# A change to a kernel

A Trainium2 kernel in Tile. Each change is traced through the code before it is run; then its result is given, and at the end why.

## The inputs

From the reference program:

~~~python
D_MODEL = 1024
BATCH = 1
SEQ = 256
DEPTH = 2
GRID_W = 64
CTX_LEN = 256
HEAD_DIM = 64
A_HEADS = (D_MODEL // HEAD_DIM) // 2
A_KV_HEADS = 2
A_WIDTH = A_HEADS * HEAD_DIM
B_HEADS = (D_MODEL // HEAD_DIM) // 2
B_WIDTH = B_HEADS * HEAD_DIM
DECAY_LORA = 64
ICLR_LORA = 64
GATE_LORA = 128
C_HEADS = D_MODEL // HEAD_DIM
C_KV_HEADS = 4
C_WIDTH = C_HEADS * HEAD_DIM
WINDOW = 128
Q_BLOCK = 128
D_FF = 2816
N_MOD = 9
ROPE_THETA = 10000.0
EPS = 1e-6
GN_EPS = 64e-5
NEG_BIG = -1e30
A_COLS = A_WIDTH + 2 * A_KV_HEADS * HEAD_DIM
A_SPLITS = (A_WIDTH, A_WIDTH + A_KV_HEADS * HEAD_DIM)
RWKV_COLS = 3 * B_WIDTH + 2 * DECAY_LORA + 2 * ICLR_LORA + GATE_LORA
RWKV_SPLITS = (B_WIDTH, 2 * B_WIDTH, 3 * B_WIDTH, 3 * B_WIDTH + 2 * DECAY_LORA,
               3 * B_WIDTH + 2 * DECAY_LORA + 2 * ICLR_LORA)
EVEN_COLS = A_COLS + RWKV_COLS
ODD_COLS = C_WIDTH + 2 * C_KV_HEADS * HEAD_DIM
ODD_SPLITS = (C_WIDTH, C_WIDTH + C_KV_HEADS * HEAD_DIM)
ATTN_QBLOCK = 128
def setup_inputs(seed=0):
    out = dict(first_inputs(seed))
    for name, value in second_inputs(seed + 1).items():
        if name != "x":
            out[name + "_2"] = value
    return out
def setup_inputs(seed=0):
    import zlib
    import numpy as np
    out = dict(_drawn_inputs(seed))
    spreads = {}
    factors = {'q_gain': 8.0,
     'k_gain': 8.0,
     'rwkv_w2': 4.206,
     'rwkv_k_k': 6.811,
     'rwkv_k_a': 4.948,
     'rwkv_gn_w': 8.0,
     'rwkv_gn_b': 8.0,
     'sink': 8.0,
     'l0_norm_2': 5.519,
     'l0_b_mod_2': 3.897,
     'l0_mla_q_norm_2': 8.0,
     'l0_mla_w_uq_2': 4.408,
     'l0_mla_kv_norm_2': 8.0,
     'l0_mlstm_conv_b_2': 64.0,
     'l0_mlstm_b_i_2': 63.922,
     'l0_mlstm_norm_2': 6.803,
     'l1_norm_2': 3.949,
     'l1_b_mod_2': 4.035,
     'l1_gla_norm_2': 8.0,
     'l1_na_rpb_2': 8.0}
    for name, (base, spread) in spreads.items():
        noise = np.random.default_rng([zlib.crc32(name.encode()), seed]).standard_normal(out[name].shape)
        drawn = base * np.exp(spread * noise) if base else spread * noise
        out[name] = __import__('jax').numpy.asarray(drawn.astype(out[name].dtype))
    for name, factor in factors.items():
        out[name] = (out[name] * factor).astype(out[name].dtype)
    return out
~~~

## The kernel

This version passes the check below. Parts that the changes do not touch are left out, as marked.

~~~python
from contextlib import ExitStack
import numpy as np
import concourse.bass as bass
import concourse.tile as tile
from concourse import mybir
F32 = mybir.dt.float32
F32R = mybir.dt.float32r
AF = mybir.ActivationFunctionType
ALU = mybir.AluOpType
AX = mybir.AxisListType
PSUM = bass.MemoryType.PSUM
D = 1024
# ... lines 13 to 16 left out
LAT = slice(0, 256)
CTX = slice(256, 512)
BOTH = slice(0, 512)
def weave(*gens):
    gens = [g if isinstance(g, tuple) else (g, 1) for g in gens]
    while gens:
        for g in list(gens):
            for _ in range(g[1]):
                try:
                    next(g[0])
                except StopIteration:
                    gens.remove(g)
                    break
# ... lines 30 to 34 left out
class Net:
# ... lines 36 to 43 left out
        self.hp = p("h", 1)
# ... lines 45 to 48 left out
    def setup(self):
        nc = self.nc
        self.par = {}
        small, at = self.load(self.const, "small"), 0
# ... lines 53 to 63 left out
        self.one = self.const.tile([128, 1], F32, name="one")
        nc.gpsimd.memset(self.one, 1.0)
        self.ident = self.par["ident"]
# ... lines 67 to 74 left out
        for k, src in (("a", "c_a"), ("b", "c_b")):
# ... lines 76 to 83 left out
        self.par[name] = t
# ... lines 85 to 98 left out
    def wload(self, w, r0, kt, c0, n):
        nc = self.nc
        _, raw = self.wraw(w[r0:r0 + kt * 128, c0:c0 + n].rearrange("(k p) n -> p k n", p=128), kt, n)
# ... lines 102 to 111 left out
    def proj(self, h, w, c0, ncols, n, done, r0=0, kt=KD, tok=slice(0, 512)):
        hi, lo = h
        step = 1024 // kt // 128 * 128
        for b in range(0, ncols, step):
            nb = min(step, ncols - b)
# ... lines 117 to 128 left out
        for s, _ in segs:
# ... lines 130 to 134 left out
    def proj_t(self, h, w, c0, ncols, toks, done, kt=KD):
# ... lines 136 to 138 left out
        for k0 in range(0, kt, step):
            wh, wl = self.wload(w, k0 * 128, step, c0, ncols)
            for t in toks:
                if k0 == 0:
                    q[t] = self.psa.tile([128, 512], F32, tag="a", name="ps_pt")
                sl = slice(t * 128, t * 128 + 128)
# ... lines 145 to 148 left out
    def mod_steps(self, name, w, fixes, gain=None):
# ... lines 150 to 152 left out
        for g in range((nch_all + 3) // 4):
# ... lines 154 to 191 left out
            sl = slice(g * 16, g * 16 + 4 * nch)
# ... lines 193 to 212 left out
        for _ in range(n):
# ... lines 214 to 223 left out
    def rstd(self, src, ngroups, ones, ntok, eps, dst, psp=None, scale=1.0):
# ... lines 225 to 230 left out
        nc.scalar.activation(dst, v, AF.Sqrt, bias=eps, scale=scale)
# ... lines 232 to 234 left out
    def stats(self, X, seg, bank=None):
        nc, pool = self.nc, self.normp
        bank = bank or (lambda name: self.psn.tile([128, 512], F32, tag="n", name=name))
# ... lines 238 to 252 left out
    def ahead(self, seg, bank=None):
# ... lines 254 to 289 left out
    def second(self, mod):
# ... lines 291 to 319 left out
        rs = [p.tile([128, 256], F32, tag=f"nacc{z}", name="nrs") for z in range(2)]
# ... lines 321 to 323 left out
        nc.vector.tensor_tensor(gg, g, self.M["s0"][:, 0, 8:16], ALU.mult)
# ... lines 325 to 329 left out
    def residual(self, ps, m, name, j, segs, X=None):
        X = self.X if X is None else X
# ... lines 332 to 334 left out
    def ffn(self, l, f, name, j, segs, ticks, before=lambda: None, tail=lambda: None):
# ... lines 336 to 338 left out
        with ExitStack() as es:
# ... lines 340 to 359 left out
            for half, pairs in enumerate((range(0, 6), range(6, 11))):
# ... lines 361 to 377 left out
                rest = 4 if two and half else 0
                wide = 8 // (nk - 8)
                side = {}
                def blocks(m):
                    r = pairs[0] * 256
                    if m % wide == 0:
                        side[0] = self.wload(w_out, r + 1024, nk - 8, m * 128, wide * 128)
                    c = slice(m % wide * 128, m % wide * 128 + 128)
# ... lines 386 to 391 left out
                for m in range(8 - rest):
                    b = blocks(m)
                    product(*b, slice(0, n))
# ... lines 395 to 406 left out
    def even_mixer(self, segs, ring):
        nc, tc = self.nc, self.tc
        w = self.i["even_w_in"]
        with ExitStack() as es:
# ... lines 411 to 416 left out
            for name in ("em_par", "em_lora", "em_mask"):
# ... lines 418 to 422 left out
            rt = T("rt", [128, 4, 512])
            qt = [T(f"q{m}", [128, 512]) for m in range(4)]
            lg = T("lg", [128, 512])
            c0 = T("c0", [128, 15])
            nc.vector.tensor_tensor(c0, mu[:, 0], mu[:, 1], ALU.add)
# ... lines 428 to 434 stand in the diff
            lora = [T(f"lora{j}", [128, 512]) for j in range(2)] + [lg]
            ka, kb = T("ka", [128, 512]), T("kb", [128, 512])
            va = T("va", [128, 4, 128])
            def shift(j, ps, out):
                v = lambda t: t.rearrange("p (s t) -> p s t", s=2)
# ... lines 440 to 442 left out
            with e2:
                pp = e2.enter_context(tc.tile_pool(name="emp", bufs=1))
# ... lines 445 to 451 left out
                def done_k(m, ps):
# ... lines 453 to 455 left out
                    self.rstd(sq, 2, self.par["head"], 512, self.eps[:, 0:1], kkr[:, m])
                def done_qk(dst, gain):
                    def f(m, ps):
                        d = dst[m]
                        sq = pp.tile([128, 512], F32, tag="t", name="qsq", bufs=2)
                        nc.scalar.activation(sq, ps, AF.Square)
                        r = pp.tile([128, 4, 2], F32, tag="qr", name="qr", bufs=2)
                        self.rstd(sq, 2, self.par["head64"], 512, self.eps[:, 0:1], r)
                        raw = pp.tile([128, 512], F32, tag="t2", name="qraw", bufs=2)
                        nc.scalar.activation(raw, ps, AF.Copy, scale=gain)
                        rb = self.psx.tile([128, 512], F32, tag="x", name="ps_qr")
                        self.bcast_heads(pp, rb, r)
                        nc.vector.tensor_tensor(d, raw, rb, ALU.mult)
                        self.rope1(d[:, :256], LAT)
                    return f
                def done_v(m, ps):
                    raw = pp.tile([128, 512], F32, tag="t2", name="vraw", bufs=2)
                    nc.scalar.copy(raw, ps)
                    tr = self.psx.tile([128, 512], F32, tag="x", name="ps_vt")
                    for t in range(4):
                        nc.tensor.transpose(tr[:, t * 128:(t + 1) * 128], raw[:, t * 128:(t + 1) * 128], self.ident)
                    nc.vector.tensor_copy(va.rearrange("p t f -> p (t f)"), tr)
# ... lines 478 to 483 left out
                self.proj(h, w, 768, 512, 512, lambda m, ps: shift(m, ps, rt[:, m]))
                self.proj(h, w, 1792, 512, 512, lambda m, ps: shift(8 + m, ps, vt[:, m]))
# ... lines 486 to 488 left out
            def out(e3, pb):
                parts = []
                def place(k):
                    if k % 4 == 0:
                        parts.append([pool.tile([128, 4, 512], F32R, tag=tag, name=f"o{n}", bufs=b)
                                      for n, pool, tag, b in (("h", front, "kt" if k else "vt", 1), ("l", pb, "AR", 2))])
# ... lines 495 to 504 left out
    def attend(self, p, pss, pst, pso, heads, q0s, n, q, k, v, scale, out, pre=None, sink=None, ahead=2, reverse=False, ring=True):
# ... lines 506 to 508 left out
        E, PT = {}, {}
        def scores(u):
# ... lines 511 to 524 left out
            if sink is not None:
# ... lines 526 to 529 left out
            E[u] = e
        def turn(u, i):
            m, par, b = u
            e = E.pop(u)
# ... lines 534 to 536 left out
            tr = pst.tile([128, 512], F32, tag="t", name="ps_ptr")
            for j in range(nk):
                nc.tensor.transpose(tr[:, j * 128:(j + 1) * 128], e[:, j * 128:(j + 1) * 128], self.ident)
            src = tr[:, :n].rearrange("p (k q) -> p k q", k=nk)
            src = src[:, :, ::-1] if reverse else src
            nc.scalar.copy(PT[m, par][:, :nk, b * 128:(b + 1) * 128], src)
        def values(m):
            o = pso.tile([128, 512], F32, tag="o", name="ps_o")
            for j in range(nk):
                for par in range(2):
                    nc.tensor.matmul(o[64 * par:64 * par + 64, :nq], v(2 * m + par, j), PT[m, par][:, j, :nq],
                                     start=j == 0, stop=j == nk - 1, tile_position=(0, 64 * par))
            out(m, o[:, :nq])
        per = 2 * len(q0s)
# ... lines 551 to 563 left out
    def global_attention(self, p, pss, pst, pso, qt, ka, kb, va):
        nc = self.nc
        rows = lambda h: slice(64 * (h % 2), 64 * (h % 2) + 64)
        for st, n0, nk in ((0, 0, 4), (1, 256, 2)):
            yield from self.attend(
                p, pss, pst, pso, range(4), (st * 256, st * 256 + 128), nk * 128,
# ... lines 570 to 572 left out
                lambda m, o: nc.vector.tensor_copy(qt[m][:, st * 256:st * 256 + 256], o), ring=False)
    def rwkv(self, es, er, front, rt, kt, vt, lora, kkr, E, attention, out):
        nc, tc = self.nc, self.tc
        pr, lw, mk = self.par["em_par"], self.par["em_lora"], self.par["em_mask"]
        w0 = pr[:, 32:40].rearrange("p (d m) -> p d m", d=2)
        a0 = pr[:, 40:48].rearrange("p (d m) -> p d m", d=2)
        k_k, k_a, r_k, gn_w, gn_b = (pr[:, 48 + 4 * z:52 + 4 * z] for z in range(5))
        w2, a2, g2 = lw[:, 0], lw[:, 1], lw[:, 2]
        mgm = mk[:, 0:128].rearrange("p (d t) -> p d t", d=2)
        lev = mk[:, 128:320].rearrange("p (l d t) -> p l d t", l=3, d=2)
        eye = mk[:, 320:352]
# ... lines 584 to 594 stand in the diff
            half0 = pf.tile([128, 16], F32, name="half0")
            half = pf.tile([128, 1], F32, name="half")
            nc.gpsimd.memset(half, 0.5)
            nc.vector.tensor_scalar(half0, pr[:, 32:48], 0.5, None, ALU.mult)
            ka1 = pf.tile([128, 8], F32, name="ka1")
# ... lines 600 to 603 left out
            nc.gpsimd.memset(c3(reset)[:, :, 0:1], 0.0)
            nc.gpsimd.memset(EC[:, :, :, 0:1], 1.0)
            for m in range(4):
# ... lines 607 to 611 left out
                nc.vector.scalar_tensor_tensor(rk, rt[:, m], r_k[:, m:m + 1], kt[:, m], ALU.mult, ALU.mult)
                yield
                for d in range(2):
                    step = 1 - 2 * d
                    rows = slice(64 * d, 64 * d + 64)
                    z = [psf.tile([128, 512], F32, tag="f", name="ps_z") for _ in range(2)]
                    nc.tensor.matmul(z[0], w2[rows, m * 128:m * 128 + 128], lora[0][rows], start=True, stop=True)
                    nc.tensor.matmul(z[1], a2[rows, m * 128:m * 128 + 128], lora[1][rows], start=True, stop=True)
                    sg, th, cs, E, Ei = (F(n) for n in ("sg", "th", "cs", "E", "Ei"))
                    j = d * 4 + m
                    nc.scalar.activation(sg, z[0], AF.Tanh, scale=0.5, bias=half0[:, j:j + 1])
                    nc.scalar.activation(th, z[1], AF.Tanh, scale=0.5, bias=half0[:, 8 + j:9 + j])
                    nc.scalar.activation(sg, sg, AF.Identity, scale=0.5, bias=half[:, 0:1])
                    nc.vector.tensor_tensor_scan(cs[:, ::step], reset, sg[:, ::step], 0.0, ALU.mult, ALU.add)
                    nc.scalar.activation(E, cs, AF.Exp, scale=-kap)
# ... lines 627 to 633 stand in the diff
                        nc.gpsimd.tensor_copy(EC[:, d, m, 8:9], e3[:, 15:16, 31])
                        nc.gpsimd.tensor_copy(EC[:, d, m, 9:16], e3[:, 0:7, 31])
                    else:
                        a_, b_, first = slice(0, 31), slice(1, 32), 31
# ... lines 638 to 661 stand in the diff
            weave(attention(e2), features(pf, psf))
        er.close()
        p = es.enter_context(tc.tile_pool(name="rwb", bufs=1))
        psp = es.enter_context(tc.tile_pool(name="psp", bufs=1, space=PSUM))
        psw = ew.enter_context(tc.tile_pool(name="psw", bufs=1, space=PSUM))
# ... lines 667 to 824 stand in the diff
            like = lambda t, v: t.rearrange("p m (a t) -> p m a t", a=v.shape[2])
            banks = list(banks)
            def Q(name):
                banks.append(banks.pop(0))
                return P(banks[-1], name)
            rv, kv = sel(rt), sel(kt)
            gv = sel(lora[2].unsqueeze(1))[:, 0]
            yc = Q("ps_yc")
# ... lines 833 to 838 left out
            self.rstd(flat(sq), 2, self.par["head64"], 512, self.eps[:, 1:2], r, Q)
            yield
            rb = Q("ps_yr")
            self.bcast_heads(p, rb, r, "ysq")
            nc.vector.tensor_tensor(flat(ycs), flat(ycs), rb, ALU.mult)
            b = Q("ps_g2")
# ... lines 845 to 851 left out
                    nc.vector.tensor_scalar(ycs[:, m], ycs[:, m], gn_w[:, m:m + 1], gn_b[:, m:m + 1], ALU.mult, ALU.add)
            nc.vector.tensor_tensor(like(ycs, rv), like(ycs, rv), kv, ALU.add)
            nc.vector.tensor_tensor(rv, like(ycs, rv), like(b.rearrange("p (m t) -> p m t", m=4), rv), ALU.mult)
            yield
# ... lines 856 to 862 stand in the diff
            if J in (4, 5):
                g.append(readout(span(128 * J - 256), "t"))
            weave(*g)
            U = Un
        ew.close()
        self.spare = lambda name: P("t", name)
        g = out(es, p)
        weave(chain(7, U), readout(span(64), "t"), until(g, "late"))
        weave(readout(ends, ("t", "c", "s0", "s1")))
        weave(g)
# ... lines 873 to 882 left out
    def odd_mixer(self, segs):
        nc, tc = self.nc, self.tc
        w = self.i["odd_w_in"]
        with ExitStack() as es:
# ... lines 887 to 902 left out
            with e2:
                pp = e2.enter_context(tc.tile_pool(name="omp", bufs=1))
                h = self.modulated(mod, segs)
                def done_k(m, ps):
                    nc.scalar.copy(ka[m], ps[:, :384])
                    self.rope1(ka[m][:, :128], slice(128, 256))
                    nc.vector.tensor_copy(kb[m][64:128], ka[m][0:64])
                    nc.vector.tensor_copy(kb[m][0:64], ka[m][64:128])
                def done_q(m, ps):
                    nc.scalar.copy(qt[m], ps[:, :256])
# ... lines 913 to 915 left out
                self.proj(h, w, 1024, 256, 384, done_k, tok=slice(128, 512))
                self.proj_t(h, w, 1280, 256, range(1, 4), lambda t, ps: nc.scalar.copy(va[:, t - 1], ps[:, :256]))
# ... lines 918 to 928 left out
    def mla_mlstm(self, segs):
        nc, tc = self.nc, self.tc
        w = self.i["l0_w_in_2"]
        with ExitStack() as es:
            front = p = es.enter_context(tc.tile_pool(name="s0", bufs=1))
# ... lines 934 to 945 left out
            R = lambda tag, n: p.tile([128, n, 512], F32R, tag=tag, name="l" + tag)
# ... lines 947 to 950 left out
            with ExitStack() as e2:
                pp = e2.enter_context(tc.tile_pool(name="s0p", bufs=1))
                self.psum(e2, 5, 1, 0, 2)
                h, finish = self.second(mod)
                S = lambda tag, shape, bufs=1: pp.tile(shape, F32, tag=tag, name=tag, bufs=bufs)
# ... lines 956 to 1072 left out
    def mlstm_gates(self, S, ps, tmp, bias, gt, gT, em, off):
# ... lines 1074 to 1090 left out
        half = (slice(0, 32), slice(32, 64))
        for d in range(2):
            st = 1 - 2 * d
# ... lines 1094 to 1098 left out
        for j in range(4):
            m2 = S("gm_", [64, 1], 2)
            for d in range(2):
                o = self.ORDER[d][j]
                st = 1 - 2 * d
# ... lines 1104 to 1128 left out
        for st, n0, nk in ((1, 256, 2), (0, 0, 4)):
# ... lines 1130 to 1135 left out
    def mlstm(self, es, front, Gl, gT, em, off, mqk, mv, mo, z, gain):
        nc, tc = self.nc, self.tc
        p = es.enter_context(tc.tile_pool(name="ml", bufs=1))
        pss = es.enter_context(tc.tile_pool(name="mls", bufs=2, space=PSUM))
        psg = es.enter_context(tc.tile_pool(name="mlg", bufs=1, space=PSUM))
        psh = es.enter_context(tc.tile_pool(name="mlh", bufs=1, space=PSUM))
        self.spare = lambda name: pss.tile([128, 512], F32, tag="s", name=name)
        T = lambda name, shape, bufs=1: p.tile(shape, F32, tag=name, name=name, bufs=bufs)
        tri = self.par["l0_mask"].rearrange("p (d t) -> p d t", d=2)
# ... lines 1145 to 1147 left out
        for h in range(4):
            W = []
            for d in range(2):
                r, o = 32 * d + h, self.ORDER[d]
                G = psg.tile([128, 512], F32, tag="g", name="ps_gl")
# ... lines 1153 to 1207 left out
    def gla_na(self, segs):
        nc, tc = self.nc, self.tc
        w = self.i["l1_w_in_2"]
        with ExitStack() as es:
            front = p = es.enter_context(tc.tile_pool(name="s1", bufs=1))
# ... lines 1213 to 1227 left out
            nb = T("nb", [128, 8, 6, 64])
            with ExitStack() as e2:
                pp = e2.enter_context(tc.tile_pool(name="s1p", bufs=1))
# ... lines 1231 to 1233 left out
                def twice(dst, n, scale):
                    def done(m, ps):
                        for par in range(2):
                            d = dst[2 * m + par]
                            rw = slice(64 * par, 64 * par + 64)
# ... lines 1239 to 1271 left out
                for i in range(2):
                    for hd in range(8):
                        src = bass.AP(tensor=rpb.tensor, offset=rpb.offset + hd * 465 + (4 + i) * 31 - 48, ap=[[1, 64], [31, 6], [1, 64]])
# ... lines 1275 to 1298 left out
    def gla(self, es, front, gq, gk, ls, gv, z, gain):
        nc, tc = self.nc, self.tc
        p = es.enter_context(tc.tile_pool(name="gl", bufs=1))
        psg = es.enter_context(tc.tile_pool(name="glg", bufs=3, space=PSUM))
        pso = es.enter_context(tc.tile_pool(name="glo", bufs=1, space=PSUM))
        T = lambda name, shape, bufs=1: p.tile(shape, F32, tag=name, name=name, bufs=bufs)
        half = (slice(0, 64), slice(64, 128))
        tau = 1 / 16
        one = T("one", [128, 256])
# ... lines 1308 to 1313 left out
        mask = self.par["l1_mask"].rearrange("p (l t) -> p l t", t=128)
        big = self.hp.tile([128, 32, 256], F32, tag="h", name="QK")
        Q, K = ([big[:, 8 * i + l] for l in range(7)] for i in range(2))
# ... lines 1317 to 1320 left out
        for h in range(4):
            b, bs = T("b", [128, 256]), T("bs", [128, 256])
            B = T("B", [128, 2])
            for d in range(2):
                st = 1 - 2 * d
# ... lines 1326 to 1349 left out
            E = T("E", [128, 2, 256])
# ... lines 1351 to 1358 left out
            ks = T("ks", [128, 2, 128])
# ... lines 1360 to 1386 left out
            A = T("A", [128, 2, 256], 2)
            for l in range(-1, 7):
# ... lines 1389 to 1394 left out
                dst = A.rearrange("p k (u t) -> p (k u) t", t=128)[:, 0::3]
# ... lines 1396 to 1424 left out
    def out_proj(self, name, src, w, mod, j, segs):
        nc, tc = self.nc, self.tc
        n = sum(s.stop - s.start for s, _ in segs)
        with ExitStack() as e2:
            pp = e2.enter_context(tc.tile_pool(name=name, bufs=1))
# ... lines 1430 to 1435 left out
    def out_halves(self, es, src, place, early, w, mod, j, segs, tail=lambda: None):
# ... lines 1437 to 1440 left out
        def prepare(ks):
            for k in ks:
                hi[k], lo[k] = place(k)
                self.split(hi[k], lo[k], src[k], "a" if k % 2 else "v", "v")
        def part(ks, ms, first):
            for m2 in ms[::2]:
                wh, wl = self.wload(w, ks[0] * 128, 4, m2 * 128, 256)
                for m in (m2, m2 + 1):
                    if first:
                        q[m] = self.psa.tile([128, 512], F32, tag="a", name="ps_pr")
                    sl = slice(128 * (m - m2), 128 * (m - m2) + 128)
# ... lines 1452 to 1466 left out
        if end == 6:
            ks = list(early) + late
# ... lines 1469 to 1471 left out
            for s, i in segs:
                for m in (6, 7):
                    sl = slice(128 * (m - 6), 128 * (m - 6) + 128)
# ... lines 1475 to 1481 left out
    def run(self, upto=99, frm=0):
# ... lines 1483 to 1486 left out
        m0 = self.mod_steps("0", self.i["w_mod"][0], fx)
# ... lines 1488 to 1494 left out
                      self.mod_steps("s0", self.i["l0_w_mod_2"], fs, "l0_norm"), self.mod_steps("s1", self.i["l1_w_mod_2"], fs, "l1_norm")]
# ... lines 1496 to 1536 left out
        dst = self.X[:, :, LAT]
        if upto == 9:
            self.final(self.par["gains"][:, 8:16], lambda k, t: nc.scalar.copy(self.X[:, k, LAT], t))
# ... lines 1540 to 1552 left out
PARAMS = {"c_a": (8, 2), "c_b": (8, 2), "b0": (72,), "b1": (72,), "bs0": (24,), "bs1": (24,), "sel": (16,), "ident": (128,), "mean1024": (1,), "head": (2,),
          "head64": (2,), "block": (128,), "centre": (128,), "swap": (128,), "gains": (16,), "l0_norm": (8,), "l1_norm": (8,)}
def layout(I):
    A = {}
    f = lambda a: np.ascontiguousarray(np.asarray(a))
    col = lambda a: np.asarray(a).reshape(-1, 128).T
    A["x0"] = f(np.concatenate([np.asarray(I["x"])[0].T, np.asarray(I["ctx"])[0].T], axis=1).reshape(8, 128, 512).transpose(1, 0, 2))
    A["x2"] = f(np.asarray(I["ctx_2"])[0].T.reshape(8, 128, 256).transpose(1, 0, 2))
    A["c_a"] = f(np.stack([col(I["c"]), col(I["c_ctx"])], axis=-1))
    A["c_b"] = f(np.stack([col(I["c_2"]), col(I["c_ctx_2"])], axis=-1))
# ... lines 1563 to 1565 left out
    sel = np.zeros((128, 16), np.float32)
# ... lines 1567 to 1571 left out
    A["ident"] = np.eye(128, dtype=np.float32)
    A["mean1024"] = np.full((128, 1), 1 / 1024, np.float32)
    head = np.kron(np.eye(2), np.ones((64, 1))).astype(np.float32)
    A["head"], A["head64"] = head, head / 64
    A["block"] = head @ head.T
    A["centre"] = np.eye(128, dtype=np.float32) - A["block"] / 64
    A["swap"] = np.eye(128, dtype=np.float32)[np.arange(128) ^ 1]
    pos = np.arange(256)
    inv = np.float32(10000.0) ** (-np.arange(16, dtype=np.float32) / np.float32(16))
    ang = np.concatenate([(pos // 64).astype(np.float32)[:, None] * inv, (pos % 64).astype(np.float32)[:, None] * inv], axis=1)
    feat = np.arange(128) % 64
    cos, sin = np.cos(ang).T[feat // 2], np.sin(ang).T[feat // 2]
    A["rope1"] = f(np.stack([cos, np.where(feat % 2 == 0, -1, 1)[:, None] * sin], axis=1).astype(np.float32))
    g1 = lambda n: np.asarray(I[n])[0]
    A["em_par"] = f(np.concatenate([
        np.tile(g1("q_gain"), 2)[:, None], np.tile(g1("k_gain"), 2)[:, None], col(g1("rwkv_mu")), col(g1("rwkv_w0")), col(g1("rwkv_a0")),
        col(g1("rwkv_k_k")), col(g1("rwkv_k_a")), col(g1("rwkv_r_k")), col(g1("rwkv_gn_w")), col(g1("rwkv_gn_b"))], axis=1))
    A["em_lora"] = f(np.stack([g1("rwkv_w2").reshape(128, 512), g1("rwkv_a2").reshape(128, 512), g1("rwkv_g2")], axis=1))
    s_, t_ = np.arange(32)[:, None], np.arange(32)[None, :]
    tri = [s_ < t_, s_ <= t_, s_ > t_, s_ >= t_]
    lev = []
# ... lines 1593 to 1599 stand in the diff
    win = np.where(j_ > p_, np.float32(-1e30), np.float32(0))
    sink = np.zeros((128, 2, 16, 2), np.float32)
    sink[..., 0] = g1("sink")
    sink[:, 0, :, 1] = -1e30
    sink[:, 1, :, 1] = np.log(np.arange(1, 129, dtype=np.float32))[:, None]
    A["om_par"] = f(np.concatenate([win, sink.reshape(128, 64)], axis=1))
    A["gains"] = f(np.concatenate([col(I["final_gain"]), col(I["final_norm_2"])], axis=1))
    A["l0_norm"], A["l1_norm"] = f(col(I["l0_norm_2"])), f(col(I["l1_norm_2"]))
    ws = np.zeros((1024, 224), np.float32)
    l0w = np.asarray(I["l0_w_in_2"])
    gb = np.zeros((128, 4), np.float32)
# ... lines 1611 to 1617 left out
    A["l0_par"] = f(np.concatenate([
        np.zeros((128, 8), np.float32), col(I["l0_mla_q_norm_2"]), col(I["l0_mla_kv_norm_2"]), np.zeros((128, 3), np.float32),
        col(I["l0_mlstm_conv_b_2"]), col(I["l0_mlstm_norm_2"]), gb, col(np.asarray(I["l0_mlstm_conv_w_2"]))], axis=1))
    A["l0_mask"] = f(np.where(np.concatenate([p_ > j_, p_ < j_], axis=1), np.float32(1e30), np.float32(0)))
    inv = np.float32(1) / np.float32(10000.0) ** (np.arange(8, dtype=np.float32) / np.float32(8))
    ang = np.concatenate([(pos // 64).astype(np.float32)[:, None] * inv, (pos % 64).astype(np.float32)[:, None] * inv], axis=1)
    i_ = np.arange(32)
    ci = i_ // 16 * 8 + i_ % 8
    rope2 = np.zeros((96, 2, 256), np.float32)
# ... lines 1627 to 1629 left out
    A["perm2"] = np.concatenate([np.zeros((64, 32)), np.eye(32)[i_ ^ 8]]).astype(np.float32)
    A["l1_par"] = f(np.concatenate([
        col(I["l1_gla_norm_2"]), np.asarray(I["l1_gla_b_gate_2"]).reshape(2, 4, 64).transpose(0, 2, 1).reshape(128, 4)], axis=1))
    gw = np.zeros((64, 4, 128), np.float32)
    ws = np.zeros((1024, 64), np.float32)
    for d in range(2):
        gw[32 * d:32 * d + 16, :, 64 * d:64 * d + 64] = np.asarray(I["l1_gla_w_gate_2"])[d].reshape(16, 4, 64)
        ws[:, 32 * d:32 * d + 16] = np.asarray(I["l1_w_in_2"])[:, 1024 + 16 * d:1040 + 16 * d]
    A["l1_gate"], A["l1_w_s"] = gw.reshape(64, 512), ws
    m = [p_ == j_] + [((p_ >> l) != (j_ >> l)) & ((p_ >> l + 1) == (j_ >> l + 1)) for l in range(7)]
    A["l1_mask"] = f(np.concatenate(m, axis=1).astype(np.float32))
    A["anti"] = f(np.eye(128, dtype=np.float32)[::-1])
    qc, kc = 63 - np.arange(128)[:, None] % 64, np.arange(64)[None, :]
    c0 = np.clip(qc - 8, 0, 48)
    A["na_mask"] = np.where((kc >= c0) & (kc < c0 + 16), np.float32(0), np.float32(-1e31))
    for k in ("l1_w_in_2", "l1_w_out_2", "l1_na_rpb_2", "l0_w_in_2", "l0_mla_w_uq_2", "l0_mla_w_ukv_2", "l0_w_out_2"):
        A[k] = f(I[k])
    for k in ("w_mod", "ffn_in", "ffn_out", "l0_w_mod_2", "l1_w_mod_2"):
        A[k] = f(I[k])
    A["small"] = f(np.concatenate([A.pop(k).reshape(128, -1) for k in PARAMS], axis=1))
# ... lines 1650 to 1661 left out
~~~

## The check

Each version is built for the chip and then run in the instruction-level simulator with its race detector on. The run must end, and the outputs must be finite and agree with the reference within bounds. A version can fail by a data race, a semaphore race, a deadlock, NaN or inf, wrong values, a read of memory that it has not written, or a refusal by the build. The simulator fills memory that was never written with NaN and refuses most reads of bytes that still belong to an earlier tile. Tile gives a tile its slot at its first write; tiles of one tag take their slots in the order in which the code first writes them, while other ready work may be reordered; a deadlock over slots is found when the kernel is built. The race detector takes semaphore waits and drains, with what follows from them, as order. Queue order serves between TensorE's matmuls and transposes, except in the row-tile case below; on another engine it does not order a compute instruction's write after an earlier compute instruction's read, whatever the distance. It also counts as data races, when nothing orders them, two engines on one PSUM bank and 32-partition quadrant, reads included; two matmuls from different row tiles of one tiling mode into one bank and quadrant; and two Pool instructions in which different Q7 cores both read or both write the same 16 partitions, the cores being counted from each operand's start partition. A wait on an engine's compute instruction covers its earlier compute instructions. Most reads of SBUF or PSUM bytes last written under another tensor's name are refused, padding included.

## Change 1, to the kernel above

~~~diff
--- before.py
+++ after.py
@@ -428,7 +428,7 @@
             nc.vector.tensor_scalar(c0, c0, -1.0, 1.0, ALU.mult, ALU.add)
             kkr = T("kkr", [128, 4, 4, 2])
             kt, vt = (p.tile([128, 4, 512], F32, tag=n, name=n) for n in ("kt", "vt"))
-            E = T("EC", [128, 2, 4, 16]), T("EC1", [128, 2, 2, 2, 4, 16])
+            E = T("EC", [128, 2, 4, 16])
             er = es.enter_context(ExitStack())
             p = er.enter_context(tc.tile_pool(name="emr", bufs=1))
             self.load(p, "rope1")
@@ -584,11 +584,11 @@
         kap = float(np.exp(-0.5))
         ew = es.enter_context(ExitStack())
         T = lambda name, shape, bufs=1: p.tile(shape, F32, tag=name, name=name, bufs=bufs)
-        ARw = self.hp.tile([128, 2, 2, 4, 512], F32, tag="h", name="ARw")
+        ARw = self.hp.tile([128, 2, 4, 16, 2, 32], F32, tag="h", name="ARw")
         spare = [self.wtile(tag, F32) for tag in ("wr", "wh", "wl") for _ in range(3)]
         BKw = [[spare[4 * d + m].rearrange("p (c a t) -> p c a t", a=2, t=32) for m in range(4)] for d in range(2)]
         ZT, ZM = spare[8][:, 256:512], spare[8][:, 512:1024].rearrange("p (x c) -> p x c", x=2)
-        EC, EC1 = E
+        EC = E
         c3 = lambda t: t.rearrange("p (k t) -> p k t", t=32)
         def features(pf, psf):
             F = lambda name, bufs=1: pf.tile([128, 512], F32, tag=name, name=name, bufs=bufs)
@@ -627,7 +627,7 @@
                     nc.scalar.activation(Ei, cs, AF.Exp, scale=kap)
                     yield
                     e3, kk3 = c3(E), c3(kk)
-                    al = c3(ARw[:, d, 0, m])
+                    al = ARw[:, d, m, :, 0]
                     if d == 0:
                         a_, b_, first = slice(1, 32), slice(0, 31), 0
                         nc.gpsimd.tensor_copy(EC[:, d, m, 1:8], e3[:, 8:15, 31])
@@ -638,24 +638,19 @@
                         nc.gpsimd.tensor_copy(EC[:, d, m, 1:16], e3[:, 15:0:-1, 0])
                     nc.vector.tensor_tensor(al[:, :, a_], kk3[:, :, a_], e3[:, :, b_], ALU.mult)
                     nc.gpsimd.tensor_copy(al[:, :, first], kk3[:, :, first])
-                    nc.vector.tensor_tensor(ARw[:, d, 1, m], rt[:, m], E, ALU.mult)
-                    be, ka_ = (1, 0) if m % 2 == 0 else (0, 1)
+                    nc.vector.tensor_tensor(ARw[:, d, m, :, 1], c3(rt[:, m]), e3, ALU.mult)
                     t1, t2 = F("t1"), F("t2")
                     nc.gpsimd.tensor_scalar(t1, th, 0.5, 0.5, ALU.mult, ALU.add)
                     nc.gpsimd.tensor_tensor(t1, t1, kk, ALU.mult)
-                    nc.vector.tensor_tensor(BKw[d][m][:, :, be], c3(t1), c3(Ei), ALU.mult)
+                    nc.vector.tensor_tensor(BKw[d][m][:, :, 1], c3(t1), c3(Ei), ALU.mult)
                     nc.scalar.activation(t2, th, AF.Identity, scale=ka1[:, m:m + 1], bias=ka1[:, 4 + m:5 + m])
                     nc.gpsimd.tensor_tensor(t2, t2, kt[:, m], ALU.mult)
-                    nc.vector.tensor_tensor(BKw[d][m][:, :, ka_], c3(t2), c3(Ei), ALU.mult)
+                    nc.vector.tensor_tensor(BKw[d][m][:, :, 0], c3(t2), c3(Ei), ALU.mult)
                     yield
                 b = psf.tile([128, 512], F32, tag="f", name="ps_b")
                 nc.tensor.matmul(b, self.par["block"], rk, start=True, stop=True)
                 nc.vector.tensor_tensor(kt[:, m], b, vt[:, m], ALU.mult)
                 yield
-            for par in range(2):
-                one = self.par["head"][:, par:par + 1]
-                for ar in range(2):
-                    nc.vector.tensor_scalar(EC1[:, par, :, ar], EC, one, None, ALU.mult)
         with ExitStack() as e2:
             pf = e2.enter_context(tc.tile_pool(name="rwf", bufs=1))
             psf = e2.enter_context(tc.tile_pool(name="psf", bufs=3, space=PSUM))
@@ -667,158 +662,149 @@
         P = lambda tag, name, bufs=1: (psw if tag in "gw" else psp).tile([128, 512], F32, tag=tag, name=name, bufs=bufs)
         C0 = lambda J: ((2 * J + 8) % 16, 14 - 2 * J)
         WT = T("WT", [128, 256])
+        half = [slice(64 * x, 64 * x + 64) for x in range(2)]
+        Q = lambda b: slice(32 * b, 32 * b + 32)
+        VS = [T(f"VS{i}", [128, 2, 2, 4, 64]) for i in range(4)]
+        qz = lambda par, k: 2 * par + k
+        def turn_v():
+            for i, t in enumerate((2, 3, 0, 1)):
+                (nc.gpsimd if i % 2 else nc.vector).memset(VS[i], 0.0)
+                sl = slice(128 * t, 128 * t + 128)
+                tr = P("t" if i % 2 else "c", "ps_v")
+                for m in range(4):
+                    nc.tensor.transpose(tr[:, m * 128:m * 128 + 128], vt[:, m, sl], self.ident)
+                nc.scalar.copy(vt[:, :, sl], tr.rearrange("p (m f) -> p m f", m=4))
+                if i:
+                    yield
         def prepare(J, U):
             AR = U["AR"] = T("AR", [128, 2, 2, 2, 4, 64], 2)
-            MG = U["MG"] = T("MG", [128, 2, 2, 4, 64], 2)
-            TM = U["TM"] = T("TM", [128, 2, 4, 128], 2)
-            VU = U["VU"] = T("VU", [128, 2, 4, 128], 2)
-            Z = U["Z"] = T("Z", [128, 2, 2, 2, 32], 2)
+            TM = U["TM"] = T("TM", [128, 2, 2, 4, 64], 2)
+            Z = U["Z"] = T("Z", [128, 2, 4, 32], 2)
             c = C0(J)
-            Gv = [P("g", "ps_g", 2).rearrange("p (d m t) -> p d m t", d=2, m=4) for _ in range(2)]
-            for d in range(2):
-                for m in range(4):
-                    for k in range(2):
-                        ck = c[d] + k
+            G = [P("g", "ps_g", 2) for _ in range(2)]
+            Gv = [t.rearrange("p (d m t) -> p d m t", d=2, m=4) for t in G]
+            for k in range(2):
+                for d in range(2):
+                    for m in range(4):
                         for par in range(2):
-                            rw = slice(64 * par, 64 * par + 64)
-                            nc.tensor.matmul(Gv[par][64 * k:64 * k + 64, d, m], BKw[d][m][rw, ck].rearrange("p a t -> p (a t)"),
-                                             ARw[rw, d, :, m, 32 * ck:32 * ck + 32], start=True, stop=True, tile_position=(64 * par, 64 * k))
+                            rw = half[par]
+                            nc.tensor.matmul(Gv[k][half[1 - par], d, m], BKw[d][m][rw, c[d] + k].rearrange("p a t -> p (a t)"),
+                                             ARw[rw, d, m, c[d] + k].rearrange("p a t -> p (a t)"), start=True, stop=True, tile_position=(64 * par, 64 * (1 - par)))
                 yield
-            for par in range(2):
-                nc.vector.tensor_tensor(MG[:, :, par], Gv[par], mgm.unsqueeze(2).to_broadcast([128, 2, 4, 64]), ALU.mult)
-            N = spare[8][:, 0:256].rearrange("p (d r m t) -> p d r m t", d=2, r=2, m=2)
-            for q in range(4):
-                od = 1 - q % 2
-                src = MG[32 * q:32 * q + 32, :, :, od::2, 0:32].rearrange("p d r m t -> p (d r) m t")
-                dst = N[32 * q:32 * q + 32].rearrange("p d r m t -> p (d r) m t")
-                (nc.scalar.copy if q % 2 else nc.vector.tensor_copy)(dst, src)
-            f = lambda t: t.rearrange("p d r m t -> p (d r m t)")
+            N = spare[8][:, 0:256].rearrange("p (d m t) -> p d m t", d=2, m=4)
+            for k in range(2):
+                for par in range(2):
+                    (nc.scalar.copy if par else nc.vector.tensor_copy)(N[Q(qz(par, k))], Gv[k][Q(3 - 2 * par), :, :, 0:32])
+            f = lambda t: t.rearrange("p d m t -> p (d m t)")
             def masked(l):
-                nb = T("Nb", [128, 2, 2, 2, 32])
-                b4 = lambda t: t.rearrange("p d r m t -> p d (r m) t")
-                nc.gpsimd.tensor_tensor(b4(nb), b4(N), lev[:, l].unsqueeze(2).to_broadcast([128, 2, 4, 32]), ALU.mult)
+                nb = T("Nb", [128, 2, 4, 32])
+                nc.gpsimd.tensor_tensor(nb, N, lev[:, l].unsqueeze(2).to_broadcast([128, 2, 4, 32]), ALU.mult)
                 return nb
             n1 = masked(0)
-            b8 = lambda t: t.rearrange("p d r m t -> p (d r m) t")
-            nc.vector.tensor_tensor(ZM[:, 0].rearrange("p (x t) -> p x t", t=32), eye.unsqueeze(1).to_broadcast([128, 8, 32]), b8(n1), ALU.subtract)
-            yield
+            nc.vector.tensor_tensor(ZM[:, 0].rearrange("p (x t) -> p x t", t=32), eye.unsqueeze(1).to_broadcast([128, 8, 32]), n1.rearrange("p d m t -> p (d m) t"), ALU.subtract)
+            for k in range(2):
+                for par in range(2):
+                    rw = half[1 - par]
+                    nc.vector.tensor_tensor(AR[rw, par, k], Gv[k][rw], mgm[rw].unsqueeze(2).to_broadcast([64, 2, 4, 64]), ALU.mult)
+                yield
             for d in range(2):
                 tr = P("t", "ps_tm")
                 for m in range(4):
                     nc.tensor.transpose(tr[:, m * 128:m * 128 + 128], BKw[d][m][:, c[d]:c[d] + 2].rearrange("p k a t -> p (k a t)"), self.ident)
-                nc.scalar.copy(TM[:, d].rearrange("p m f -> p (m f)"), tr)
+                trv = tr.rearrange("p (m r f) -> p m r f", m=4, r=2)
+                for k in range(2):
+                    for par in range(2):
+                        nc.scalar.copy(TM[half[1 - par], k, d], trv[half[k], :, par])
                 yield
-                vd = T("vd", [128, 4, 2, 2, 32])
-                vs = vt[:, :, 32 * c[d]:32 * c[d] + 64].rearrange("p m (k t) -> p m k t", t=32)
-                for u in range(2):
-                    (nc.gpsimd.tensor_copy if u else nc.scalar.copy)(vd[:, :, :, u], vs)
-                tr = P("t", "ps_v")
-                for m in range(4):
-                    nc.tensor.transpose(tr[:, m * 128:m * 128 + 128], vd[:, m].rearrange("p k u t -> p (k u t)"), self.ident)
-                nc.scalar.copy(VU[:, d].rearrange("p m f -> p (m f)"), tr)
+                for k in range(2):
+                    ck = c[d] + k
+                    v = vt[Q(ck % 4), :, ck // 4 * 128:ck // 4 * 128 + 128]
+                    for par in range(2):
+                        nc.gpsimd.tensor_copy(VS[(2 * J + (1 - k if d else k)) % 4][Q(2 - 2 * par), par, d], v[:, :, 64 * par:64 * par + 64])
+                for par in range(2):
+                    rw = half[par]
+                    o = AR[rw, par, :, d].rearrange("p k m x -> p m k x")
+                    i0 = ARw[rw, d, :, c[d]:c[d] + 2].rearrange("p m k a t -> p m k (a t)")
+                    e = EC[rw, d, :, 2 * J:2 * J + 2]
+                    e = (e[:, :, ::-1] if d else e).unsqueeze(3).to_broadcast([64, 4, 2, 64])
+                    nc.vector.tensor_tensor(o, i0, e, ALU.mult)
                 yield
-                for par in range(2):
-                    v = lambda t: t.rearrange("p (k t) -> p k t", t=32)
-                    o = AR[:, d, par].rearrange("p a m (k t) -> p (a m) k t", t=32)
-                    i0 = ARw[:, d].rearrange("p a m t -> p (a m) t")[:, :, 32 * c[d]:32 * c[d] + 64].rearrange("p x (k t) -> p x k t", t=32)
-                    e = EC1[:, par, d].rearrange("p a m j -> p (a m) j")[:, :, 2 * J:2 * J + 2]
-                    e = (e[:, :, ::-1] if d else e).unsqueeze(3).to_broadcast([128, 8, 2, 32])
-                    nc.vector.tensor_tensor(o, i0, e, ALU.mult)
             for l in (1, 2):
                 nb = f(masked(l))
                 WX = [P("w", "ps_w", 2) for _ in range(2)]
-                half = [slice(128 * d, 128 * d + 128) for d in range(2)]
+                cols = [slice(128 * d, 128 * d + 128) for d in range(2)]
                 def each(d, out, lhsT, rhs):
                     for b in range(4):
                         for q in range(4):
                             rw, cl = slice(32 * q, 32 * q + 32), slice(128 * d + b * 32, 128 * d + b * 32 + 32)
                             nc.tensor.matmul(out(rw, b), lhsT[rw, cl], rhs(rw, cl), start=True, stop=True, tile_position=(32 * q, 32 * q))
                 for d in range(2):
-                    nc.vector.transpose(ZT[:, half[d]], ZM[:, 0, half[d]])
+                    nc.vector.transpose(ZT[:, cols[d]], ZM[:, 0, cols[d]])
                     each(d, lambda rw, b: WX[d][rw, b * 32:b * 32 + 32], ZT, lambda rw, cl: nb[rw, cl])
-                    nc.vector.transpose(WT[:, half[d]], WX[d][:, 0:128])
-                    nc.scalar.copy(ZM[:, 1, half[d]], WX[d][:, 0:128])
+                    nc.vector.transpose(WT[:, cols[d]], WX[d][:, 0:128])
+                    nc.scalar.copy(ZM[:, 1, cols[d]], WX[d][:, 0:128])
                 yield
                 for d in range(2):
                     each(d, lambda rw, b: WX[d][rw, 128:384].rearrange("p (x c) -> p x c", x=2)[:, :, b * 32:b * 32 + 32], WT, lambda rw, cl: ZM[rw, :, cl])
-                    nc.vector.tensor_tensor(ZM[:, 0, half[d]], ZM[:, 0, half[d]], WX[d][:, 128:256], ALU.subtract)
-                    nc.vector.transpose(WT[:, half[d]], WX[d][:, 256:384])
+                    nc.vector.tensor_tensor(ZM[:, 0, cols[d]], ZM[:, 0, cols[d]], WX[d][:, 128:256], ALU.subtract)
+                    nc.vector.transpose(WT[:, cols[d]], WX[d][:, 256:384])
                 yield
                 for d in range(2):
                     each(d, lambda rw, b: WX[d][rw, 384 + b * 32:416 + b * 32], WT, lambda rw, cl: ZM[rw, 0, cl])
-                    x, p_ = WX[d][:, 384:512], ZM[:, 0, half[d]]
+                    x, p_ = WX[d][:, 384:512], ZM[:, 0, cols[d]]
                     if l == 1:
                         nc.vector.tensor_tensor(p_, p_, x, ALU.add)
                     else:
-                        nc.vector.scalar_tensor_tensor(f(Z)[:, half[d]], x, -1.0, p_, ALU.mult, ALU.subtract)
+                        nc.vector.scalar_tensor_tensor(f(Z)[:, cols[d]], x, -1.0, p_, ALU.mult, ALU.subtract)
                 yield
-        state = {}
-        quads = [[(d, 2 * mp + o, par) for d in range(2) for o in range(2)] for mp in range(2) for par in range(2)]
-        pairs = [(d, m, par) for m in range(4) for par in range(2) for d in range(2)]
+        order = [(d, m, par) for m in range(4) for par in range(2) for d in range(2)]
         def chain(J, U):
-            AR, MG, TM, VU, Z = (U[n] for n in ("AR", "MG", "TM", "VU", "Z"))
+            AR, TM, Z = (U[n] for n in ("AR", "TM", "Z"))
             c = C0(J)
             for i in range(2):
                 pos = 2 * J + i
-                S = state.get("S")
-                hf = (i, 1 - i)
-                hr = [slice(64 * x, 64 * x + 64) for x in hf]
-                cr = [slice(32 * x, 32 * x + 32) for x in hf]
-                quad = lambda d, m: 2 * hf[d] + 1 - m % 2
-                Q = lambda b: slice(32 * b, 32 * b + 32)
-                pr_ = [slice(64 * r, 64 * r + 64) for r in range(2)]
-                RU = P("c", "ps_ru")
-                R, Ups = (RU[:, 256 * z:256 * z + 256].rearrange("p (m r v) -> p m r v", m=2, r=2) for z in range(2))
-                for four in quads:
-                    for d, m, par in four:
-                        b, kq = quad(d, m), 2 * hf[d] + m % 2
-                        nc.tensor.matmul(R[Q(b), m // 2, par], MG[Q(kq), d, par, m, 0:32], VU[Q(kq), d, m, par * 64:par * 64 + 64],
-                                         start=True, stop=S is None, tile_position=(32 * kq, 32 * b))
-                    for d, m, par in four if S is not None else ():
-                        b = quad(d, m)
-                        nc.tensor.matmul(R[Q(b), m // 2, par], AR[:, d, par, 0, m, cr[d]], S[:, d, m], start=False, stop=True, tile_position=(0, 32 * b))
-                rs = T("rs", [128, 2, 2, 64], 2)
-                nc.vector.tensor_copy(rs.rearrange("p m r v -> p (m r v)"), RU[:, 0:256])
+                S, Sn = VS[pos % 4], VS[(pos + 1) % 4]
+                ks = (i, 1 - i)
+                RY, ups, st = P("c", "ps_ru"), P("s0", "ps_u"), P("s1", "ps_st")
+                R = RY[:, 0:256].rearrange("p (m v) -> p m v", m=4)
+                Y = RY[:, 256:512].rearrange("p (d m t) -> p d m t", d=2, m=4)
+                up = ups[:, 0:256].rearrange("p (m v) -> p m v", m=4)
+                Sv = st.rearrange("p (d m v) -> p d m v", d=2, m=4)
+                for d, m, par in order:
+                    b = qz(par, ks[d])
+                    nc.tensor.matmul(R[Q(b), m], AR[:, par, ks[d], d, m, 0:32], S[:, par, d, m], start=True, stop=True, tile_position=(0, 32 * b))
+                rs = T("rs", [128, 4, 64], 2)
+                nc.vector.tensor_copy(rs, R)
                 yield
-                for d, m, par in sum(quads, []):
-                    b = quad(d, m)
-                    nc.tensor.matmul(Ups[Q(b), m // 2, par], Z[Q(b), d, par, m // 2], rs[Q(b), m // 2, par], start=True, stop=True, tile_position=(32 * b, 32 * b))
+                for d, m, par in order:
+                    b = qz(par, ks[d])
+                    nc.tensor.matmul(up[Q(b), m], Z[Q(b), d, m], rs[Q(b), m], start=True, stop=True, tile_position=(32 * b, 32 * b))
                 for d in range(2):
-                    for od in range(2):
-                        b = quad(d, od)
-                        (nc.scalar.copy if od else nc.vector.tensor_copy)(VU[Q(b), d, od::2], Ups[Q(b)].rearrange("p m r v -> p m (r v)"))
+                    for par in range(2):
+                        (nc.scalar.copy if par else nc.vector.tensor_copy)(S[Q(3 - 2 * par), par, d], up[Q(qz(par, ks[d]))])
                 yield
-                SY = [P(f"s{d}", "ps_st") for d in range(2)]
-                Sv = [t[:, 0:256].rearrange("p (m v) -> p m v", m=4) for t in SY]
-                Yv = [t[:, 256:384].rearrange("p (m t) -> p m t", m=4) for t in SY]
-                for d, m, par in pairs:
-                    nc.tensor.matmul(Sv[d][pr_[par], m], TM[hr[d], d, m, par * 64:par * 64 + 64], VU[hr[d], d, m, par * 64:par * 64 + 64],
-                                     start=True, stop=True, tile_position=(64 * hf[d], 64 * par))
-                Sn = T("S", [128, 2, 4, 64], 2)
-                if S is not None:
+                for d, m, par in order:
+                    h = half[1 - par]
+                    nc.tensor.matmul(Sv[half[par], d, m], TM[h, ks[d], d, m], S[h, par, d, m], start=True, stop=True, tile_position=(64 * (1 - par), 64 * par))
+                if pos:
                     se = T("se", [128, 2, 4, 64])
-                    nc.gpsimd.tensor_tensor(se, S, EC[:, :, :, pos:pos + 1].to_broadcast([128, 2, 4, 64]), ALU.mult)
+                for par in range(2):
+                    rw = half[par]
+                    if pos:
+                        nc.gpsimd.tensor_tensor(se[rw], S[rw, par], EC[rw, :, :, pos:pos + 1].to_broadcast([64, 2, 4, 64]), ALU.mult)
+                        nc.vector.tensor_tensor(Sn[rw, par], se[rw], Sv[rw], ALU.add)
+                    else:
+                        nc.vector.tensor_copy(Sn[rw, par], Sv[rw])
+                yield
+                for d, m, par in order:
+                    nc.tensor.matmul(Y[half[par], d, m], S[:, par, d, m], AR[:, par, ks[d], d, m, 32:64], start=True, stop=True, tile_position=(0, 64 * par))
                 for d in range(2):
-                    if S is None:
-                        nc.vector.tensor_copy(Sn[:, d], Sv[d])
-                    else:
-                        nc.vector.tensor_tensor(Sn[:, d], se[:, d], Sv[d], ALU.add)
-                state["S"] = Sn
-                yield
-                for m0 in range(4):
-                    four = pairs[4 * m0:4 * m0 + 4]
-                    for d, m, par in four if S is not None else ():
-                        nc.tensor.matmul(Yv[d][pr_[par], m], S[:, d, m], AR[:, d, par, 1, m, cr[d]], start=True, stop=False, tile_position=(0, 64 * par))
-                    for d, m, par in four:
-                        nc.tensor.matmul(Yv[d][pr_[par], m], VU[hr[d], d, m, par * 64:par * 64 + 64], MG[hr[d], d, par, m, 32:64],
-                                         start=S is None, stop=True, tile_position=(64 * hf[d], 64 * par))
-                for d in range(2):
-                    ck = c[d] + hf[d]
+                    ck = c[d] + ks[d]
                     yo = rt[:, :, 32 * ck:32 * ck + 32]
                     if pos % 8 < 4:
-                        nc.scalar.copy(yo, Yv[d])
+                        nc.scalar.copy(yo, Y[:, d])
                     else:
-                        nc.vector.tensor_tensor(yo, yo, Yv[d], ALU.add)
+                        nc.vector.tensor_tensor(yo, yo, Y[:, d], ALU.add)
                 yield
         def readout(sel, banks):
             flat = lambda t: t.rearrange("p m t -> p (m t)")
@@ -856,7 +842,7 @@
         span = lambda t0: lambda t: t[:, :, t0:t0 + 128].unsqueeze(2)
         ends = lambda t: t[:, :, 0:256].rearrange("p m (a t) -> p m a t", a=4)[:, :, 0::3]
         U = {}
-        weave(prepare(0, U))
+        weave(turn_v(), prepare(0, U))
         for J in range(7):
             Un = {}
             g = [chain(J, U), (prepare(J + 1, Un), 2)]
@@ -1593,7 +1579,10 @@
     for b, w in ((1, 2), (2, 8), (8, 32)):
         u = (s_ < t_) & (s_ // b != t_ // b) & (s_ // w == t_ // w)
         lev += [u, u.T]
-    A["em_mask"] = f(np.tile(np.concatenate(tri + lev + [s_ == t_], axis=1).astype(np.float32), (4, 1)))
+    mask = np.tile(np.concatenate(tri + lev + [s_ == t_], axis=1).astype(np.float32), (4, 1)).reshape(2, 2, 32, -1)
+    for d in range(2):
+        mask[:, 1, :, 64 * d:64 * d + 32] = 0
+    A["em_mask"] = f(mask.reshape(128, -1))
     A["even_w_in"], A["even_w_out"] = f(g1("even_w_in")), f(g1("even_w_out"))
     A["odd_w_in"], A["odd_w_out"] = f(g1("odd_w_in")), f(g1("odd_w_out"))
     p_, j_ = np.arange(128)[:, None], np.arange(128)[None, :]
~~~

### Trace

1. The hunks, in order.
- 428, 584: `EC1` is dropped; `ARw` becomes [128,2,4,16,2,32], still 8192 elements, tag `h`.
- 627, 638: `al` and r go to `a`=0,1 of each chunk; `BKw` is fixed to k at 0, beta at 1; the `EC1` loop goes.
- 667: new `VS[0..3]` (4096 B each); `turn_v` transposes `vt` in place through banks `c`, `t`; `MG`, `VU`, `vd`, `S` go; `AR` is [p,par,k,d,m,64]; `chain` uses `c`, `s0`, `s1` with single matmuls.
- 856: `weave(turn_v(), prepare(0, U))`.
- 1593: mask columns 0:32 and 64:96 are zeroed on quadrants 1 and 3.

2. Space. `VS` adds 16384 B. `MG` 8192, `VU` 8192, `vd` 2048 and `S` 4096 are freed, so the pool shrinks. `AR` keeps 2048 elements, the size of the `ol` tile [128,4,512] that shares its tag. PSUM: g×2, w×2, t, c, s0, s1 make 8 banks.

3. Is `vt` turned before it is read? The first `turn_v` step runs i=0,1 (`if i: yield`), so t=2,3. `prepare` then issues k=0; i=2 follows, then k=1, then i=3. The `VS` fills come two yields after the `N` copies. All four memsets and transposes are traced earlier. The printed reads of untransposed `vt` end in `features` (`kt[:, m], b, vt[:, m]`); `readout` takes `rt`, `kt` and `lora[2]`.

4. Which V lands where? After the turn, chunk ck is `vt[Q(ck % 4), :, ck // 4 * 128:...]`.
- J=0: c=(8,14). d=0 sends chunks 8,9 to `VS[0]`,`VS[1]`; d=1 sends 14 to `VS[1]`, 15 to `VS[0]`. `chain` at pos 0 has ks=(0,1): chunks 8 and 15.
- J=4: c=(0,6), slots 0,1 again.
- J=7: c=(6,0), slots 2,3; pos 15 has ks=(1,0): chunks 7 and 0.
The indices match on all three trips.

5. Does the ring overwrite live data? For par=0 the state is rows 0:64, V is Q2, U is Q3. For par=1 V is Q0, U is Q1, the state is rows 64:128. `prepare(J+1)` fills slots (2J+2)%4 and (2J+3)%4, last read at pos 2J-2 and 2J-1 in `chain(J-1)`. `chain(J)` writes `Sn[rw, par]` into slot (2J+2)%4, on rows disjoint from V. Nothing live is lost.

6. Stale U in R. `matmul(R[Q(b), m], AR[:, par, ks[d], d, m, 0:32], S[:, par, d, m])` contracts all 128 rows, U rows included. Those hold 0 from the memset at pos 0 to 3 and the finite U of pos-4 later. The matching `AR` rows are `Gv[k][rw] * mgm[rw]`. `Gv` rows are (a t) on `half[1-par]`, so beta sits on Q3 or Q1, where `mask[:, 1, :, 64 * d:64 * d + 32] = 0`. The stale term is zero. At pos 0 the state rows are the memset zero, which replaces `S is None`.

7. `N` is now copied unmasked from `Gv[k][Q(3 - 2 * par), :, :, 0:32]`. Its only printed reader is `masked`, and `lev` is built from `s_ < t_` and its transpose, so the triangle is still applied. `lev` (128:320) and `eye` (320:352) lie outside the zeroed columns. The largest growth factor is exp(0.607·32), about 3e8, finite. `N`, `Z`, `R`, `rs` and `up` all use quadrant 2·par+k.

8. Who writes all of `AR` and `TM`? `AR[half[1-par], par, k]` covers both d; `AR[half[par], par, :, d]` is written per d as p m k x against `e` [64,4,2,64], reversed for d=1. Every byte is written. `TM[half[1 - par], k, d]` takes `trv[half[k], :, par]`: rows k then beta, facing V then U in `S[h, par, d, m]`. `Sn` is still `S*EC[pos] + Sv`, and Y reads `S` after U is stored.

9. Row tiles in one bank and quadrant?
- G: row 0 writes quadrants 2,3, row 64 writes 0,1.
- `up`: row 32b writes quadrant b; ks differ, so b takes 0 to 3.
- `Sv`: row 64 writes quadrants 0,1, row 0 writes 2,3.
- R and Y: row 0 only.
Each quadrant sees one row tile. The Trainium skill, "PSUM — Partial Sum Buffer", warns that a second `first_mm` clears another group's bits. Every new matmul is `start=True, stop=True`, so nothing accumulates, and data already in the bank stays readable.

10. Two engines on a bank. On `ups`, VectorE reads Q0/Q1 and ScalarE Q2/Q3. On `G[k]`, ScalarE reads Q1 and VectorE later reads `half[0]`. This is one tile, and Tile serializes same-bank pairs of two engines within a tensor. The same holds for VectorE's R copy, the Y matmuls and ScalarE's Y copy on `RY`. Tags `c`, `s0`, `s1` are released by readers that need no later slot, so no cycle forms.

11. Operands. Pool touches only SBUF. VectorE ops take at most one PSUM input, and the two SBUF inputs `i0`, `e` both start at `rw`. The local `half` of `features` and `Q` of `readout` shadow the outer `half` and `Q` only inside them.

12. The Pool copies change partitions: `vt[Q(ck % 4)]` to `VS[..][Q(2 - 2 * par)]`. The check counts cores from each operand's start partition, so operands with different starts are modelled. Do different cores meet on the same partitions?
- The same `vt` bytes are always read from the same start, hence by the same cores.
- The Pool memsets of `VS[1]`, `VS[3]` (core 4 on partitions 64 to 79) precede a copy by core 0 into the same bytes. This is a write after write on one tile, which Tile tracks. The Trainium skill, "GPSIMD Engine Reference", states that consecutive Pool instructions are no barrier between cores, so the order rests on that wait.
- At J=0, d=1 core 0 reads partitions 64 to 79 of `vt`. The next Pool op of `prepare`, `masked(1)`, reads those partitions of `N` with core 4. The tensors differ and share no dependency. `se[rw]` at start 64 meets `masked` likewise.
Whether such a pair on different tensors is a hazard, the Trainium skill does not say. The semaphores are all Tile's, and no printed line decides this case.

13. Weighing. Indices, coverage, masks, accumulation and row tiles close on printed lines, and no fault is certain on every schedule. The riskiest new data access is the 128-row R matmul over stale U rows, closed by `memset(VS[i], 0.0)` and `mask[:, 1, :, 64 * d:64 * d + 32] = 0`. The possible fault is a Pool core race from step 12; behind it stands a refusal of the partition-shifting Pool copy. The forecast is a pass, with a data race the likeliest failure.

Verdict before the run: it passes the check (chance of passing: 59 in 100).

### Result

The version passed the check.

## Why change 1 passed

A near version failed with a data race:

~~~text
PsumBankConflict: PSUM bank conflict (core 0): PE WRITE(ps_u_5465) and the earlier PE WRITE(ps_u_5465) both use PSUM bank 2, partitions 96-127, and nothing orders them: the earlier instruction is PE instruction #3162 and engine PE is only synchronized with PE instructions through #3155. PSUM collision: two Tensor Engine matmuls from different row tiles (stationary operands at SBUF partitions 0 and 32, tiling mode 32x32) write the same PSUM bank quadrant (partitions 96-127 and 96-127) without ordering. The PE array runs different row tiles of one tiling mode concurrently; on trn2 this is NRT error 1004 (PSUM_COLLISION) at 4 or more fp32 columns per matmul and silently wrong sums at 1-2 column [cut]
~~~

From that version to this one:

~~~diff
--- before.py
+++ after.py
@@ -769,5 +769,6 @@
                 R = RY[:, 0:256].rearrange("p (m v) -> p m v", m=4)
                 Y = RY[:, 256:512].rearrange("p (d m t) -> p d m t", d=2, m=4)
-                up, Sv = (t.rearrange("p (d m v) -> p d m v", d=2, m=4) for t in (ups, st))
+                up = ups[:, 0:256].rearrange("p (m v) -> p m v", m=4)
+                Sv = st.rearrange("p (d m v) -> p d m v", d=2, m=4)
                 for d, m, par in order:
                     b = qz(par, ks[d])
@@ -777,9 +778,9 @@
                 yield
                 for d, m, par in order:
-                    b, u = qz(par, ks[d]), 3 - 2 * par
-                    nc.tensor.matmul(up[Q(u), d, m], Z[Q(b), d, m], rs[Q(b), m], start=True, stop=True, tile_position=(32 * b, 32 * u))
-                for par in range(2):
-                    u = Q(3 - 2 * par)
-                    (nc.scalar.copy if par else nc.vector.tensor_copy)(S[u, par], up[u])
+                    b = qz(par, ks[d])
+                    nc.tensor.matmul(up[Q(b), m], Z[Q(b), d, m], rs[Q(b), m], start=True, stop=True, tile_position=(32 * b, 32 * b))
+                for d in range(2):
+                    for par in range(2):
+                        (nc.scalar.copy if par else nc.vector.tensor_copy)(S[Q(3 - 2 * par), par, d], up[Q(qz(par, ks[d]))])
                 yield
                 for d, m, par in order:
~~~

The most fragile place is the U stage of `chain`: sixteen 32x32 matmuls into `ups`, issued back to back with queue order only between them. The rule, from the check's list of races and the Trainium skill, "PSUM — Partial Sum Buffer", is that two TensorE writes from different row tiles of one tiling mode must not share a bank and quadrant unordered.

The line `matmul(up[Q(b), m], Z[Q(b), d, m], rs[Q(b), m], ..., tile_position=(32 * b, 32 * b))` keeps it: row tile b writes only quadrant b, and since `ks` holds 0 and 1, `qz(par, ks[d])` gives four distinct b. The move to the U rows is left to the copies into `S[Q(3 - 2 * par), par, d]`.

The near version wrote `up[Q(u), d, m]` with `u = 3 - 2 * par`. For par=0, u is 3, partitions 96-127, while b is `ks[d]`, 0 for one direction and 1 for the other. Those are the message's "stationary operands at SBUF partitions 0 and 32" on `ps_u`. Disjoint columns per d gave no protection, since the message counts by quadrant; each matmul writes 64 fp32 columns, above the 4 at which it names error 1004. The kernel before the change had the same diagonal form, with four distinct values of `quad(d, m)`.

The trace in hindsight. Step 9 decided it: "`up`: row 32b writes quadrant b; ks differ, so b takes 0 to 3". Step 13 named the R matmul as riskiest, whereas the near version's fault lay in `up`.

Step 3 miscounts: the `VS` fills come three yields after the `N` copies, not two (one after each k of the masked `AR` writes, one after the `TM` copies). Its conclusion stands, since all four turns of `vt` are traced before the fills.

Step 3 rested on left-out lines for later readers of `vt`, and step 2 formed no pool total; the build and the matching outputs settle both. The Pool pairs of step 12 raised no race in this run, and the partition-shifting Pool copy was accepted by the build; behaviour on a chip is not run.

To carry over. When a change moves the outputs of tiled matmuls within one PSUM tile, list the row position and output quadrant of every matmul of one tiling mode, and check that no quadrant receives two row tiles with nothing ordering them; disjoint columns do not separate them.
